# A change to a kernel

A Trainium2 kernel in raw Bass. Each change is traced through the code before it is run; then its result is given, and at the end why.

## The inputs

From the reference program:

~~~python
D_MODEL = 1024
BATCH = 1
SEQ = 256
DEPTH = 2
N_MIXERS = 2
N_HEADS = 8
HEAD_DIM = D_MODEL // N_HEADS
DIFF_HALF = HEAD_DIM // 2
MOBA_BLOCK = 256
MOBA_TOPK = 3
Q_BLOCK = 128
D_FF = -(-8 * D_MODEL // (3 * 256)) * 256
N_BUCKETS = 32
MAX_EXACT = N_BUCKETS // 2
MAX_DISTANCE = 2048
N_MOBA_LAYERS = (DEPTH + 1) // 2
N_DIFF_LAYERS = DEPTH // 2
RMS_EPS = 1e-6
NEG_INF = -1e30
DEPTH_2 = 1
D_MIX = D_MODEL
D_POOL = D_MIX // 2
D_LRU = D_MIX - D_POOL
POOL_WINDOWS = (2, 4, 8, 16)
N_POOL_GROUPS = len(POOL_WINDOWS)
POOL_GROUP_WIDTH = D_POOL // N_POOL_GROUPS
LRU_HEADS = 8
LRU_BLOCK = D_LRU // LRU_HEADS
CONV_WIDTH = 4
LRU_C = 8.0
D_FF_2 = 4 * D_MODEL
PLE_DIM = 256
D_IN_PROJ = D_POOL + D_LRU + D_LRU
_drawn_inputs = setup_inputs
def setup_inputs(seed=0):
    out = dict(first_inputs(seed))
    for name, value in second_inputs(seed + 1).items():
        if name != "x":
            out[name + "_2"] = value
    return out
def setup_inputs(seed=0):
    import zlib
    import numpy as np
    out = dict(_drawn_inputs(seed))
    spreads = {}
    factors = {'pool_b_2': 8.0,
     'pool_scale_2': 3.873,
     'conv_b_2': 8.0,
     'gate_a_b_2': 64.0,
     'gate_x_b_2': 64.0,
     'norm_ple_g_2': 36.693,
     'b_ple_gate_2': 200.0}
    for name, (base, spread) in spreads.items():
        noise = np.random.default_rng([zlib.crc32(name.encode()), seed]).standard_normal(out[name].shape)
        drawn = base * np.exp(spread * noise) if base else spread * noise
        out[name] = __import__('jax').numpy.asarray(drawn.astype(out[name].dtype))
    for name, factor in factors.items():
        out[name] = (out[name] * factor).astype(out[name].dtype)
    return out
~~~

## The kernel

This version passes the check below. Parts that the changes do not touch are left out, as marked.

~~~python
import math
from contextlib import ExitStack
import numpy as np
import concourse.bass as bass
from concourse import mybir
F32 = mybir.dt.float32
F32R = mybir.dt.float32r
BF16 = mybir.dt.bfloat16
ACT = mybir.ActivationFunctionType
ALU = mybir.AluOpType
AX_X = mybir.AxisListType.X
P = 128
D = 1024
KT = D // P
S = 256
ST = S // P
DEPTH = 2
HEADS = 8
HD = D // HEADS
HALF = HD // 2
D_FF = -(-8 * D // (3 * 256)) * 256
# ... lines 22 to 27 left out
D_MIX_HALF = D // 2
CT = D_MIX_HALF // P
POOL_WINDOWS = (2, 4, 8, 16)
MAX_WINDOW = max(POOL_WINDOWS)
# ... lines 32 to 39 left out
FF_CHUNKS = D_FF // 256
UP_CHUNKS = D_FF_2 // 256
PER_LAYER = 3 * PAIRS + KT // 2 + 3 * FF_CHUNKS
# ... lines 43 to 45 left out
MIX_IN = DEPTH * PER_LAYER
MIX_OUT = MIX_IN + 6
MLP = MIX_OUT + 4
PLE_PROJ = MLP + 2 * UP_CHUNKS
# ... lines 50 to 54 left out
MISC = 3
FF_ACC = [4, 5, 6, 7]
PROJ_BANKS = [1, 2, 4, 5]
OP_ACC = [0, 1, 2, 7]
ROW_C = 6 * DEPTH * KT
R_NORM, R_MIX, R_MLP, R_PLE, R_FINAL, R_PLE_B, R_CONV_W, R_CONV_B, R_GA_B = 0, 64, 72, 80, 88, 96, 104, 120, 124
# ... lines 61 to 64 left out
class Slab:
    def __init__(self, first, stride=0, i=0):
        self.first, self.stride, self.i = first, stride, i
    def __add__(self, k):
        return Slab(self.first + k, self.stride, self.i)
    @property
    def place(self):
        return self.first % RING
    @property
    def turn(self):
        return self.first // RING + (self.stride // RING) * self.i if self.stride else self.first // RING
    def plus(self, k):
        return self.first + k + self.stride * self.i if self.stride else self.first + k
# ... lines 78 to 93 left out
def build(nc, x, c, rel_bias, ada_w, ada_b, norm_g, moba_w_qkv, moba_w_o, diff_w_qkv, diff_w_o, diff_lambda,
# ... lines 95 to 97 left out
    V, A, T, G = nc.vector, nc.scalar, nc.tensor, nc.gpsimd
    ds = bass.ds
    LINE = 3 * P
    line_dram = nc.dram_tensor("bias_line", (HEADS, LINE), F32, kind="Internal").ap()
    with ExitStack() as ctx:
        def sb(name, shape, dt=F32):
            return ctx.enter_context(nc.sbuf_tensor(name, shape, dt))
        def sem(name):
            return ctx.enter_context(nc.semaphore(name))
# ... lines 107 to 111 left out
        xt = sb("xt", [P, KT, S])
        y = sb("y", [P, KT, S])
        sq = sb("sq", [P, 2, 2, S])
        h_hi = sb("h_hi", [P, KT, S], F32R)
        h_lo = sb("h_lo", [P, KT, S], F32R)
        o_hi = sb("o_hi", [P, KT, S], F32R)
        o_lo = sb("o_lo", [P, KT, S], F32R)
        silu_g = sb("silu_g", [P, 2, S])
        hid = sb("hid", [P, 2, S])
        hid_hi = sb("hid_hi", [P, 2, S], F32R)
        hid_lo = sb("hid_lo", [P, 2, S], F32R)
        qkv = sb("qkv", [P, 3, 2, S])
        bias = sb("bias", [P, HEADS, LINE])
# ... lines 125 to 127 left out
        tabB = sb("tabB", [P, P])
        tabC = sb("tabC", [P, 32])
        ident = sb("ident", [P, P])
        flip = sb("flip", [P, P])
        ones = sb("ones", [P, P])
        zeros = sb("zeros", [P, 512], BF16)
        c_act = sb("c_act", [P, KT])
        c_pair = sb("c_pair", [P, 2])
        mods = sb("mods", [P, 12, KT])
# ... lines 137 to 142 stand in the diff
        eps = sb("eps", [P, 1])
        lam_in = sb("lam_in", [P, 4, HALF])
        lam_prod = sb("lam_prod", [P, 2, HALF])
# ... lines 146 to 152 left out
        lruc = sb("lruc", [P, 8, CT])
# ... lines 154 to 160 left out
        xb, gate_r, gate_i, a_t, th, mult = (view(n) for n in range(6))
# ... lines 162 to 164 left out
        gelu_t = bflat[:, CT * S:2 * CT * S].rearrange("p (t s) -> p t s", t=CT)
        pool_d = bflat[:, 2 * CT * S:3 * CT * S].rearrange("p (t s) -> p t s", t=CT)
        PADW = MAX_WINDOW
        asum = ada_sum[:].rearrange("p a b -> p (a b)")
        win = [asum[:, n * 1280:n * 1280 + CT * (PADW + S)].rearrange("p (t s) -> p t s", t=CT) for n in range(2)]
        up = y[:].rearrange("p a b -> p (a b)")[:, 0:CT * (PADW + S)].rearrange("p (t s) -> p t s", t=CT)
        proj = bias[:].rearrange("p a b -> p (a b)")[:, 0:KT * S].rearrange("p (t s) -> p t s", t=KT)
        gate = silu_g
        out_tok = ada_raw[:, 0]
        x_tok = y[:].rearrange("p a b -> p (a b)").rearrange("p (t d) -> p t d", t=ST)
        ps = ctx.enter_context(nc.psum_tensor("ps", [P, 8, 512], F32))
        def acc(banks, t):
            return ps[:, banks[t // 2], (t % 2) * S:(t % 2) * S + S]
        slab_loaded = [sem(f"slab_loaded_{i}") for i in range(RING)]
        slab_hi, slab_lo, slab_done = sem("slab_hi"), sem("slab_lo"), sem("slab_done")
        first_mods = [sem(f"first_mods_{i}") for i in range(6)]
        ada_loaded = [sem(f"ada_loaded_{i}") for i in range(ADA_RING)]
        ada_acc, ada_zero, ada_reduced, mod_ready, gain_ready = (
            sem(n) for n in ("ada_acc", "ada_zero", "ada_reduced", "mod_ready", "gain_ready"))
        c_pair_ready = sem("c_pair_ready")
        rows_loaded, small_loaded, x_loaded = sem("rows_loaded"), sem("small_loaded"), sem("x_loaded")
        rowsA_loaded = sem("rowsA_loaded")
        ident_step, const_ready, diag_zero = sem("ident_step"), sem("const_ready"), sem("diag_zero")
        tab_turned, tab_ready, c_ready = sem("tab_turned"), sem("tab_ready"), sem("c_ready")
        rel_turned, rel_ready, line_zero, line_ready, line_stored, bias_loaded = (
            sem(n) for n in ("rel_turned", "rel_ready", "line_zero", "line_ready", "line_stored", "bias_loaded"))
        x_turned, x_ready, x_pool_ready, y_gained = (
            sem(n) for n in ("x_turned", "x_ready", "x_pool_ready", "y_gained"))
        sq_ready, sq_used, sum_done, rms_ready, rstd_ready = (
            sem(n) for n in ("sq_ready", "sq_used", "sum_done", "rms_ready", "rstd_ready"))
        h_norm, h_hi_ready, h_ready = sem("h_norm"), sem("h_hi_ready"), sem("h_ready")
        acc_done, y_scaled = sem("acc_done"), sem("y_scaled")
        qkv_out, s_done, s_biased, s_max, s_negmax, s_exp, s_rsum, s_mixed, p_ready = (
            sem(n) for n in ("qkv_out", "s_done", "s_biased", "s_max", "s_negmax", "s_exp", "s_rsum",
                             "s_mixed", "p_ready"))
        pt_done, pt_ready, pv_done, o_hi_ready, o_ready = (
            sem(n) for n in ("pt_done", "pt_ready", "pv_done", "o_hi_ready", "o_ready"))
        head_copied, head_sq, head_sum, head_rms, head_rstd, head_norm = (
            sem(n) for n in ("head_copied", "head_sq", "head_sum", "head_rms", "head_rstd", "head_norm"))
        silu_ready, hid_ready, hid_hi_ready, hid_lo_ready, acc_cleared = (
            sem(n) for n in ("silu_ready", "hid_ready", "hid_hi_ready", "hid_lo_ready", "acc_cleared"))
        relu_ready = sem("relu_ready")
        lam_step, lam_exp = sem("lam_step"), sem("lam_exp")
        lruc_exp, lruc_step = sem("lruc_exp"), sem("lruc_step")
        mix_out, conv_step, conv_done, gates_done, gates_out, lru_exp, lru_step, lru_mult, lru_scan = (
            sem(n) for n in ("mix_out", "conv_step", "conv_done", "gates_done", "gates_out", "lru_exp",
                             "lru_step", "lru_mult", "lru_scan"))
        pads_zero, pool_step, pool_done, pool_mm, pool_out, gelu_ready, lru_ready = (
            sem(n) for n in ("pads_zero", "pool_step", "pool_done", "pool_mm", "pool_out", "gelu_ready",
                             "lru_ready"))
        mix_hi, mix_ready = sem("mix_hi"), sem("mix_ready")
# ... lines 216 to 223 stand in the diff
        def first_mod_place(m):
            if 3 <= m < 6:
                return raw[:, m - 3].rearrange("p (k n) -> p k n", k=2), first_mods[m % 6]
            return ada_raw[:, (m + 1) % ADA_RING], first_mods[m % 6]
        def wait_x(engine, update, b):
            if 1 <= update <= 4:
                if b < 2:
                    engine.wait_ge(x_pool_ready, 2 * (update - 1) + b + 1)
                else:
                    engine.wait_ge(x_ready, 2 + 2 * update + b - 1)
            else:
                engine.wait_ge(x_ready, (4 * update if update == 0 else 4 * update - 8) + b + 1)
# ... lines 236 to 247 left out
        def _(sp):
# ... lines 249 to 259 left out
            def first_mod(m):
# ... lines 261 to 263 left out
                sp.dma_start(buffer, rows(ada_w[0][:, ds(m // 4 * D, D)], m % 4)).then_inc(done, 16)
# ... lines 265 to 329 left out
            for t in range(ST):
                sp.wait_ge(out_act, t + 1)
                sp.wait_ge(out_dve, t + 1)
                sp.dma_start(out[0, t * P:(t + 1) * P, :], out_tok[:, t]).then_inc(stored, 16)
            sp.wait_ge(stored, 16 * ST)
        @block.gpsimd
        def _(pool):
            def load_ada(l, kp, col, place, need):
                pool.wait_ge(ada_acc, need)
                pool.dma_start(ada_raw[:, place], rows(ada_w[l][:, ds(col, D)], kp)).then_inc(ada_loaded[place], 16)
            G.memset(ident[:], 0.0).then_inc(ident_step, 1)
# ... lines 341 to 356 left out
            for first, at, width in ((0, 0, S), (P, S, P)):
                src = bass.AP(line_dram.tensor, first, [[1, P], [LINE, HEADS], [1, width]])
                pool.dma_start(bias[:, :, at:at + width], src).then_inc(bias_loaded, 16)
# ... lines 360 to 365 left out
            def add_y_pairs(i):
                for b in range(2):
                    pair = slice(2 * b, 2 * b + 2)
                    pool.wait_ge(y_scaled, 4 * i + b + 1)
                    G.tensor_tensor(xt[:, pair], xt[:, pair], y[:, pair], ALU.add).then_inc(x_pool_ready, 1)
# ... lines 371 to 379 left out
            pool.wait_ge(o_ready, DEPTH * PAIRS)
# ... lines 381 to 384 left out
        def _(pe):
            def three(out_ap, hi_s, lo_s, hi_m, lo_m, start, stop):
                T.matmul(out_ap, hi_s, hi_m, start=start, stop=False, skip_group_check=True)
                T.matmul(out_ap, hi_s, lo_m, start=False, stop=False, skip_group_check=True)
                return T.matmul(out_ap, lo_s, hi_m, start=False, stop=stop, skip_group_check=True)
            def col_slab(n, h_base=None, norm=None):
                pe.wait_ge(slab_lo, n.plus(1))
                wh, wl = as_cols(w_hi[:, n.place]), as_cols(w_lo[:, n.place])
                for k in range(KT):
                    if h_base is not None:
                        pe.wait_ge(h_ready, h_base + k + 1)
                    for o in range(2):
                        cs = slice(o * P, o * P + P)
                        last = three(ps[:, n.place, o * S:(o + 1) * S], wh[:, k, cs], wl[:, k, cs],
                                     h_hi[:, k], h_lo[:, k], k == 0 and o == 0, k == KT - 1)
# ... lines 400 to 408 stand in the diff
                for k in range(KT):
                    for t in range(ST):
                        ts = slice(t * P, t * P + P)
                        last = three(ps[:, n.place, t * 256:(t + 1) * 256], h_hi[:, k, ts], h_lo[:, k, ts],
                                     wh[:, k], wl[:, k], k == 0 and t == 0, k == KT - 1)
                last.then_inc(slab_done, 1)
            def row_slab(n, banks, hi, lo, first, final, norm=None):
                pe.wait_ge(slab_lo, n.plus(1))
                wh, wl = as_rows(w_hi[:, n.place]), as_rows(w_lo[:, n.place])
                for t in range(KT):
                    cs = slice(t * P, t * P + P)
                    for k in range(2):
                        last = three(acc(banks, t), wh[:, k, cs], wl[:, k, cs], hi[:, k], lo[:, k],
                                     first and k == 0 and t % 2 == 0, final and k == 1)
                    if final and t % 2 == 1 and t < KT - 1:
                        last.then_inc(acc_done, 1)
                        if norm is not None and t > 1:
                            sum_pair(norm, t // 2 - 1)
                last.then_inc(slab_done, 1)
# ... lines 428 to 437 stand in the diff
                for b in range(KT // 2):
                    sum_pair(norm, b)
            def reduce_mods(bank, slots, first=0):
                for s in range(first, slots):
                    for t in range(KT):
                        last = T.matmul(ps[:, bank, s * KT + t:s * KT + t + 1], ada_sum[:, s, t * P:(t + 1) * P],
                                        ones[:, 0:1], start=True, stop=True)
                last.then_inc(ada_reduced, 1)
            def clear_acc(banks):
                for b in banks:
                    T.matmul(ps[:, b], zeros[:, 0:P], zeros[:], start=True, stop=True, skip_group_check=True)
# ... lines 449 to 464 left out
            T.transpose(ps[:, 2, 0:P], rowsB, ident[:]).then_inc(tab_turned, 1)
# ... lines 466 to 476 left out
            pe.wait_ge(rms_ready, 1)
# ... lines 478 to 483 left out
            for l in range(DEPTH):
# ... lines 485 to 523 left out
                def pair(j, n, first):
# ... lines 525 to 542 left out
                for j in range(KT // 2):
# ... lines 544 to 554 left out
                    js = slice(2 * j, 2 * j + 2)
# ... lines 556 to 568 left out
                with pe.Fori(0, (FF_CHUNKS - 1) // 2) as i:
                    for c2 in range(2):
                        n = Slab(FFN[l] + 2 + 3 * c2, 6, i)
                        pe.wait_ge(hid_ready, i * 2 + (FF_CHUNKS * l + c2 + 1))
# ... lines 573 to 582 left out
                if l == 0:
                    sum_squares(4)
            hb = 8 * 4
            for s in range(4):
                if s == 3:
                    pe.wait_ge(mix_out, 1)
                col_slab(Slab(MIX_IN + s), hb if s == 0 else None, 8 if s == 0 else None)
            pe.wait_ge(conv_done, 1)
            pe.wait_ge(late_loaded, 16 * N_LATE)
            pe.wait_ge(y_gained, 16)
            for g in range(2):
                for t in range(CT):
# ... lines 595 to 619 stand in the diff
                    pe.wait_ge(relu_ready, i * 3 + (c3 + 1))
                    col_slab(n)
                    pe.wait_ge(hid_lo_ready, i * 3 + (H0 + c3 + 1))
                    row_slab(n + 1, FF_ACC, hid_hi[:], hid_lo[:], False, False)
            for o in range(2):
                for t in range(ST):
                    last = T.transpose(ps[:, MISC, o * S + t * P:o * S + (t + 1) * P], p_in[:, t, o * P:(o + 1) * P],
                                       ident[:])
# ... lines 628 to 650 stand in the diff
                if n.first >= N_SLABS:
                    return
                act.wait_ge(slab_loaded[n.place], n.turn * 16 + 16)
                if n.stride or n.first >= RING:
                    act.wait_ge(slab_done, n.plus(1 - RING))
                A.activation(w_hi[:, n.place], raw[:, n.place], ACT.Copy).then_inc(slab_hi, 1)
            def norm(k, src, wait, after=None):
                A.preload_act_table(ACT.Sqrt)
                for b in range(KT // 2):
                    wait(b)
                    if 4 * k + b >= 2:
                        act.wait_ge(sq_used, 4 * k + b - 1)
                    A.activation(sq[:, b % 2], src(b), ACT.Square).then_inc(sq_ready, 1)
                    if after:
                        after(b)
                act.wait_ge(sq_used, 4 * k + 4)
                A.activation(rms[:], ps[:, MISC, 0:S], ACT.Sqrt, bias=eps[:, 0:1], scale=1.0 / D)\
                    .then_inc(rms_ready, 1)
            def norm_x(k, update):
                norm(k, lambda b: xt[:, 2 * b:2 * b + 2], lambda b: wait_x(act, update, b))
            def norm_y(k, i, banks, slab, gains, gains_done):
                def gained(b):
                    if b == 0:
                        act.wait_ge(gain_ready, gains_done)
                    for t in (2 * b, 2 * b + 1):
                        last = A.activation(y[:, t], acc(banks, t), ACT.Copy, scale=gains[:, t:t + 1])
                    last.then_inc(y_gained, 1)
                def complete(b):
                    if b < 3:
                        act.wait_ge(acc_done, 3 * i + b + 1)
# ... lines 681 to 693 stand in the diff
                act.wait_ge(sq_used, 4 * k + 4)
                A.activation(rms[:], ps[:, MISC, 0:S], ACT.Sqrt, bias=eps[:, 0:1], scale=1.0 / D)\
                    .then_inc(rms_ready, 1)
            def h_high(i, shift):
                for t in range(KT):
                    act.wait_ge(h_norm, 8 * i + t + 1)
                    if shift is None:
                        A.activation(h_hi[:, t], y[:, t], ACT.Copy).then_inc(h_hi_ready, 1)
                    else:
                        A.activation(h_hi[:, t], y[:, t], ACT.Identity, bias=mods[:, shift, t:t + 1])\
# ... lines 704 to 706 left out
            for b in range(4):
                act.wait_ge(x_turned, b + 1)
                A.activation(xt[:, 2 * b:2 * b + 2], ps[:, 4 + b], ACT.Copy).then_inc(x_ready, 1)
            act.wait_ge(const_ready, 3)
            norm_x(0, 0)
            for b, bank in enumerate(FLIP_BANKS):
                act.wait_ge(bias_turned, b + 1)
                A.activation(bias_flat[:, b * 512:(b + 1) * 512], ps[:, bank], ACT.Copy).then_inc(bias_ready, 1)
# ... lines 715 to 717 left out
            for l in range(DEPTH):
                units = 1 + l
                def exps(pairs):
                    act.wait_ge(s_negmax, pairs)
                    for u in range(2 * units):
                        A.activation(prob[:, u, 0:S], prob[:, u, 0:S], ACT.Exp, bias=maxes[:, 0, u:u + 1],
                                     accum_out=sums[:, 0, u:u + 1])
                        last = A.activation(prob[:, u, S:S + P], prob[:, u, S:S + P], ACT.Exp,
                                            bias=maxes[:, 1, u:u + 1], accum_out=sums[:, 1, u:u + 1])
                    last.then_inc(s_exp, 1)
                def copy_turned(pairs):
                    act.wait_ge(pt_done, pairs)
                    A.activation(pt[:], ps[:, 5:7, 0:LINE], ACT.Copy).then_inc(pt_ready, 1)
                def heads_out(pairs, at):
                    act.wait_ge(pv_done, pairs)
                    if l == 0:
                        A.activation(o_hi[:, at], ps[:, MISC], ACT.Copy).then_inc(o_hi_ready, 1)
                    else:
                        act.wait_ge(o_ready, pairs - 1)
                        A.activation(hid[:], ps[:, MISC], ACT.Copy).then_inc(head_copied, 1)
                        A.activation(silu_g[:], ps[:, MISC], ACT.Square).then_inc(head_sq, 1)
# ... lines 739 to 742 left out
                def heads_hi(j, at):
                    act.wait_ge(head_norm, j)
                    A.activation(o_hi[:, at], hid[:], ACT.Copy).then_inc(o_hi_ready, 1)
                def pair(j, n, first):
                    pairs = j + PAIRS * l
                    split_hi(n + 2)
                    act.wait_ge(slab_done, n.plus(1))
# ... lines 750 to 752 left out
                    act.wait_ge(slab_done, n.plus(2))
                    A.activation(qkv[:, 1], ps[:, (n + 1).place], ACT.Copy).then_inc(qkv_out, 1)
# ... lines 755 to 761 left out
                    act.wait_ge(slab_done, n.plus(3))
                    A.activation(qkv[:, 2], ps[:, (n + 2).place], ACT.Copy).then_inc(qkv_out, 1)
# ... lines 764 to 782 left out
                def gated(n, chunk):
                    act.wait_ge(slab_done, n.plus(1))
                    A.activation(silu_g[:], ps[:, n.place], ACT.Silu).then_inc(silu_ready, 1)
                def hidden_hi(chunk):
                    act.wait_ge(hid_ready, chunk)
                    A.activation(hid_hi[:], hid[:], ACT.Copy).then_inc(hid_hi_ready, 1)
# ... lines 789 to 794 left out
                with act.Fori(0, (FF_CHUNKS - 1) // 2) as i:
                    for c2 in range(2):
# ... lines 797 to 800 left out
                        split_hi(n + 4)
                        act.wait_ge(slab_done, n.plus(3))
                        hidden_hi(i * 2 + (FF_CHUNKS * l + c2 + 2))
                split_hi(Slab(FFN[l] + 3 * FF_CHUNKS + 1))
                norm_y(3 + 4 * l, 2 * l + 1, FF_ACC, FFN[l] + 3 * FF_CHUNKS - 1, gain[:, 4 * l + 3], 4 + 4 * l)
                if l == 0:
                    norm_x(4, 2)
                    h_high(2, 6 + SH_A)
                    act.wait_ge(lam_step, 2)
                    A.activation(lam_s[:, 2:4], lam_s[:, 0:2], ACT.Exp).then_inc(lam_exp, 1)
# ... lines 811 to 818 stand in the diff
                for t in range(CT):
                    b = tabB[:, R_GA_B + t:R_GA_B + t + 1] if g == 0 else tabC[:, R_GX_B + t:R_GX_B + t + 1]
                    last = A.activation(dst[:, t], ps[:, 4 + 2 * g + t // 2, (t % 2) * S:(t % 2) * S + S],
                                        ACT.Sigmoid, bias=b)
# ... lines 823 to 826 left out
            for t in range(CT):
                A.activation(a_t[:, t], gate_r[:, t], ACT.Exp, scale=lruc[:, 7, t:t + 1])
                last = A.activation(th[:, t], gate_r[:, t], ACT.Tanh, scale=lruc[:, 7, t:t + 1])
# ... lines 830 to 849 stand in the diff
                act.wait_ge(hid_lo_ready, chunk - 1)
# ... lines 851 to 858 stand in the diff
                    n = Slab(MLP + 1 + 2 * c3, 6, i)
                    split_hi(n + 2)
                    split_hi(n + 3)
                    act.wait_ge(slab_done, n.plus(2))
# ... lines 863 to 870 stand in the diff
                        act.wait_ge(acc_done, 3 * 6 + b + 1)
# ... lines 872 to 879 stand in the diff
                for o in range(2):
                    t = 2 * j + o
# ... lines 882 to 891 stand in the diff
                if n.first >= N_SLABS:
                    return
                dve.wait_ge(slab_hi, n.plus(1))
                V.tensor_tensor(w_lo[:, n.place], raw[:, n.place], w_hi[:, n.place].bitcast(F32),
                                ALU.subtract).then_inc(slab_lo, 1)
            def ada(m, place, count, slot, scalars, fresh, buffer=None, loaded=None):
                buffer = ada_raw[:, place] if buffer is None else buffer
# ... lines 899 to 927 left out
            def inverse_rms(k):
                dve.wait_ge(rms_ready, k + 1)
                V.reciprocal(rstd[:], rms[:]).then_inc(rstd_ready, 1)
                dve.wait_ge(rstd_ready, k + 1)
# ... lines 932 to 959 left out
            def bank_done(b, sums, slab):
                if b < 3:
                    dve.wait_ge(acc_done, 3 * sums + b + 1)
                else:
                    dve.wait_ge(slab_done, slab + 1)
            def add_y(k, i):
                inverse_rms(k)
                for b in range(4):
                    pair = slice(2 * b, 2 * b + 2)
                    dve.wait_ge(y_gained, 4 * i + b + 1)
                    V.tensor_tensor(y[:, pair], y[:, pair], rstd_pair, ALU.mult).then_inc(y_scaled, 1)
                    if b > 1:
                        dve.wait_ge(y_scaled, 4 * i + b + 1)
                        V.tensor_tensor(xt[:, pair], xt[:, pair], y[:, pair], ALU.add).then_inc(x_ready, 1)
            def add_acc(sums, banks, slab, i, gains):
                for b in range(4):
                    bank_done(b, sums, slab)
                    V.tensor_tensor(xt[:, 2 * b:2 * b + 2], xt[:, 2 * b:2 * b + 2],
                                    ps[:, banks[b]].rearrange("p (o s) -> p o s", o=2), ALU.add)\
                        .then_inc(x_ready, 1)
                    if b:
                        raw_low(i, 2 * b - 2, gains)
                        raw_low(i, 2 * b - 1, gains)
                raw_low(i, 6, gains)
                raw_low(i, 7, gains)
            V.memset(ones[:], 1.0).then_inc(const_ready, 1)
            V.memset(zeros[:], 0.0).then_inc(const_ready, 1)
            V.memset(eps[:], EPS).then_inc(const_ready, 1)
# ... lines 988 to 992 left out
            for m in range(8):
                if m == 4:
                    dve.wait_ge(tab_turned, 2)
                    V.tensor_copy(tabB[:], ps[:, 2, 0:P]).then_inc(tab_ready, 1)
# ... lines 997 to 1009 left out
            for l in range(DEPTH):
# ... lines 1011 to 1034 left out
                def normalised(pairs, j):
                    U = 2 * units
                    dve.wait_ge(s_exp, pairs)
                    V.reciprocal(rsums[:, :, 0:U], sums[:, :, 0:U]).then_inc(s_rsum, 1)
# ... lines 1039 to 1063 left out
                def heads_low(pairs, at):
                    dve.wait_ge(o_hi_ready, pairs)
                    if l == 0:
                        V.tensor_tensor(o_lo[:, at], ps[:, MISC].rearrange("p (h s) -> p h s", h=2),
                                        o_hi[:, at].bitcast(F32), ALU.subtract).then_inc(o_ready, 1)
# ... lines 1069 to 1071 left out
                def heads_normalised(j):
                    dve.wait_ge(head_rms, j)
                    V.reciprocal(sq[:, 1], sq[:, 0]).then_inc(head_rstd, 1)
# ... lines 1075 to 1077 left out
                def pair(j, n, first):
# ... lines 1079 to 1129 left out
                def hidden(n, chunk):
                    dve.wait_ge(silu_ready, chunk)
                    dve.wait_ge(slab_done, n.plus(2))
# ... lines 1133 to 1175 left out
                if l == 0:
# ... lines 1177 to 1180 left out
                    V.tensor_scalar(lruc[:, 0], tabC[:, R_L:R_L + CT], -1.0, None, ALU.mult).then_inc(lruc_step, 1)
# ... lines 1182 to 1185 left out
                    V.tensor_tensor(lruc[:, 1], tabC[:, R_L:R_L + CT], lruc[:, 0], ALU.min).then_inc(lruc_step, 1)
                    dve.wait_ge(gain_ready, 7)
                add_y(3 + 4 * l, 2 * l + 1)
                if l == 0:
                    h_input(4, 2, gain[:, 4], 6 + SH_A)
                    dve.wait_ge(lam_exp, 1)
                    V.tensor_tensor(lam_s[:, 0:1], lam_s[:, 3:4], lam_s[:, 2:3], ALU.subtract).then_inc(lam_step, 1)
# ... lines 1193 to 1211 left out
                    step(V.tensor_scalar(lruc[:, 6], tabC[:, R_L:R_L + CT], 0.0, LRU_C, ALU.min, ALU.mult))
                    step(V.scalar_tensor_tensor(out=lruc[:, 7], in0=q, scalar=-2.0 * LRU_C, in1=lruc[:, 6],
                                                op0=ALU.mult, op1=ALU.add))
                    assert done[0] == LRUC_STEPS
                else:
                    for t in range(KT):
# ... lines 1218 to 1224 stand in the diff
                dve.wait_ge(slab_done, MIX_IN + s + 1)
# ... lines 1226 to 1232 stand in the diff
                        w = tabB[:, R_CONV_W + k * CT + t:R_CONV_W + k * CT + t + 1]
                        if k == 0:
                            last = V.tensor_scalar(xb[:, t], ul[:, t, 0:S], w, tabB[:, R_CONV_B + t:R_CONV_B + t + 1],
                                                   ALU.mult, ALU.add)
                        else:
                            last = V.scalar_tensor_tensor(out=xb[:, t], in0=ul[:, t, k:k + S], scalar=w,
                                                          in1=xb[:, t], op0=ALU.mult, op1=ALU.add)
                        last.then_inc(conv_step, 1)
# ... lines 1241 to 1254 stand in the diff
            dve.wait_ge(mix_out, 4)
            src = up
            for g in range(len(POOL_WINDOWS)):
                dst, lag = win[g % 2], 1 << g
                V.tensor_tensor(dst[:, g:CT, PADW:], src[:, g:CT, PADW:], src[:, g:CT, PADW - lag:PADW - lag + S],
# ... lines 1260 to 1266 stand in the diff
                                       in1=up[:, g, PADW + w:], op0=ALU.mult, op1=ALU.subtract)
            for g, w in enumerate(POOL_WINDOWS):
                last = V.tensor_tensor(pool_d[:, g, 0:w], win[g % 2][:, g, PADW:PADW + w], inv_t[:, 0:w], ALU.mult)
            last.then_inc(pool_step, 1)
            dve.wait_ge(pool_step, 5)
            for g, w in enumerate(POOL_WINDOWS):
                last = V.tensor_tensor(pool_d[:, g, 0:w], pool_d[:, g, 0:w], up[:, g, PADW:PADW + w], ALU.subtract)
# ... lines 1274 to 1314 stand in the diff
                dve.wait_ge(hid_ready, chunk - 1)
                V.scalar_tensor_tensor(out=silu_g[:], in0=bank(n), scalar=0.0, in1=rstd_pair, op0=ALU.max,
                                       op1=ALU.mult).then_inc(relu_ready, 1)
            def squared_lo(chunk):
                dve.wait_ge(hid_hi_ready, chunk)
                V.tensor_tensor(hid_lo[:], hid[:], hid_hi[:].bitcast(F32), ALU.subtract).then_inc(hid_lo_ready, 1)
            n = Slab(MLP)
            split_lo(n + 2)
            inverse_rms(9)
            rectified(n, H0 + 1)
            squared_lo(H0 + 1)
            with dve.Fori(0, (UP_CHUNKS - 1) // 3) as i:
                for c3 in range(3):
                    n = Slab(MLP + 1 + 2 * c3, 6, i)
                    split_lo(n + 2)
                    rectified(n, i * 3 + (H0 + c3 + 2))
                    split_lo(n + 3)
# ... lines 1332 to 1338 stand in the diff
            inverse_rms(10)
            split_lo(Slab(PLE_GATE + 2))
            dve.wait_ge(proj_out, 4)
            for j in range(4):
                js = slice(2 * j, 2 * j + 2)
                dve.wait_ge(slab_done, PLE_GATE + j + 1)
                if j:
                    dve.wait_ge(gate_mixed, j)
                V.tensor_tensor(gate[:], bank(Slab(PLE_GATE + j)), rstd_pair, ALU.mult).then_inc(gate_scaled, 1)
                dve.wait_ge(gate_out, j + 1)
                V.tensor_tensor(proj[:, js], gate[:], proj[:, js], ALU.mult).then_inc(gate_mixed, 1)
# ... lines 1350 to 1362 stand in the diff
        'gate_x_b_2', 'lru_L_2', 'w_out_2', 'norm_mlp_g_2', 'w_up_2', 'w_down_2', 'norm_ple_g_2',
        'w_ple_gate_2', 'b_ple_gate_2', 'w_ple_proj_2', 'norm_final_g_2']
def kernel(**inputs):
# ... lines 1366 to 1376 left out
~~~

## The check

Each version is built for the chip and then run in the instruction-level simulator with its race detector on. The run must end, and the outputs must be finite and agree with the reference within bounds. A version can fail by a data race, a semaphore race, a deadlock, NaN or inf, wrong values, a read of memory that it has not written, or a refusal by the build. The simulator fills memory that was never written with NaN and refuses most reads of bytes that still belong to an earlier tile. The race detector takes semaphore waits and drains, with what follows from them, as order. Queue order serves between TensorE's matmuls and transposes, except in the row-tile case below; on another engine it does not order a compute instruction's write after an earlier compute instruction's read, whatever the distance. It also counts as data races, when nothing orders them, two engines on one PSUM bank and 32-partition quadrant, reads included; two matmuls from different row tiles of one tiling mode into one bank and quadrant; and two Pool instructions in which different Q7 cores both read or both write the same 16 partitions, the cores being counted from each operand's start partition. A wait on an engine's compute instruction covers its earlier compute instructions. Most reads of SBUF or PSUM bytes last written under another tensor's name are refused, padding included.

## Change 1, to the kernel above

~~~diff
--- before.py
+++ after.py
@@ -137,6 +137,7 @@
         gain = sb("gain", [P, 4 * DEPTH, KT])
         rms = sb("rms", [P, S])
         rstd = sb("rstd", [P, S])
+        rstd_tok = sb("rstd_tok", [P, ST])
         maxes = sb("maxes", [P, 2, 4])
         sums = sb("sums", [P, 2, 4])
         rsums = sb("rsums", [P, 2, 4])
@@ -216,8 +217,8 @@
         p_turned, p_hi_ready, p_lo_ready = (sem(n) for n in ("p_turned", "p_hi_ready", "p_lo_ready"))
         proj_out, gate_scaled, gate_out, gate_mixed = (
             sem(n) for n in ("proj_out", "gate_scaled", "gate_out", "gate_mixed"))
-        final_ready, final_turned, final_out, stored = (
-            sem(n) for n in ("final_ready", "final_turned", "final_out", "stored"))
+        final_ready, final_turned, rms_turned, stored = (
+            sem(n) for n in ("final_ready", "final_turned", "rms_turned", "stored"))
         out_act, out_dve, lru_in, inv_ready, rel_loaded, late_loaded = (
             sem(n) for n in ("out_act", "out_dve", "lru_in", "inv_ready", "rel_loaded", "late_loaded"))
         lam_loaded, bias_turned, bias_ready = sem("lam_loaded"), sem("bias_turned"), sem("bias_ready")
@@ -400,9 +401,9 @@
                     if k == KT - 1:
                         last.then_inc(slab_done, 1)
                     if norm is not None and k in (3, 5, 7):
-                        sum_pair(norm, (k - 3) // 2)
+                        sum_pair(norm, (k - 3) // 2, y)
                 if norm is not None:
-                    sum_pair(norm, 3)
+                    sum_pair(norm, 3, y)
             def v_slab(n):
                 pe.wait_ge(slab_lo, n.plus(1))
                 wh, wl = as_cols(w_hi[:, n.place]), as_cols(w_lo[:, n.place])
@@ -428,10 +429,11 @@
                 if norm is not None:
                     sum_pair(norm, 2)
                     sum_pair(norm, 3)
-            def sum_pair(norm, b):
+            def sum_pair(norm, b, squares=None):
                 pe.wait_ge(sq_ready, 4 * norm + b + 1)
                 for o in range(2):
-                    last = T.matmul(ps[:, MISC, 0:S], ones[:], sq[:, b % 2, o], start=b == 0 and o == 0,
+                    tile = sq[:, b % 2, o] if squares is None else squares[:, 2 * b + o]
+                    last = T.matmul(ps[:, MISC, 0:S], ones[:], tile, start=b == 0 and o == 0,
                                     stop=b == 3 and o == 1, skip_group_check=True)
                 last.then_inc(sq_used, 1)
             def sum_squares(norm):
@@ -595,25 +597,25 @@
                     last = T.matmul(ps[:, 4 + 2 * g + t // 2, (t % 2) * S:(t % 2) * S + S], small_w[:, g, t],
                                     xb[:, t], start=True, stop=True)
                 last.then_inc(gates_done, 1)
-            pe.wait_ge(mix_out, 3)
+            pe.wait_ge(mix_out, 2)
             col_slab(Slab(MIX_IN + 4))
-            col_slab(Slab(MIX_IN + 5))
             pe.wait_ge(pool_done, 1)
             pe.wait_ge(gates_out, 2)
             for t in range(CT):
                 last = T.matmul(ps[:, 4 + t // 2, (t % 2) * S:(t % 2) * S + S], small_w[:, 2, t], pool_d[:, t],
                                 start=True, stop=True)
             last.then_inc(pool_mm, 1)
+            pe.wait_ge(mix_out, 3)
+            col_slab(Slab(MIX_IN + 5))
             pe.wait_ge(gates_out, 4)
-            pe.wait_ge(mix_out, 6)
             for j in range(KT // 2):
                 pe.wait_ge(mix_ready, j // 2 + 1)
                 js = slice(2 * j, 2 * j + 2)
-                row_slab(Slab(MIX_OUT + j), OP_ACC, o_hi[:, js], o_lo[:, js], j == 0, j == 3)
+                row_slab(Slab(MIX_OUT + j), FF_ACC, o_hi[:, js], o_lo[:, js], j == 0, j == 3)
+            H0 = DEPTH * FF_CHUNKS
+            col_slab(Slab(MLP), 8 * 5, 9)
             wait_x(pe, 5, 3)
             clear_acc(FF_ACC)
-            H0 = DEPTH * FF_CHUNKS
-            col_slab(Slab(MLP), 8 * 5, 9)
             with pe.Fori(0, (UP_CHUNKS - 1) // 3) as i:
                 for c3 in range(3):
                     n = Slab(MLP + 1 + 2 * c3, 6, i)
@@ -628,23 +630,33 @@
             last.then_inc(p_turned, 1)
             pe.wait_ge(hid_lo_ready, H0 + UP_CHUNKS)
             row_slab(Slab(MLP + 2 * UP_CHUNKS - 1), FF_ACC, hid_hi[:], hid_lo[:], False, True)
+            pe.wait_ge(p_lo_ready, 1)
             wait_x(pe, 6, 1)
-            pe.wait_ge(p_lo_ready, 1)
-            row_slab(Slab(PLE_PROJ), PROJ_BANKS, hid_hi[:], hid_lo[:], True, True)
+            row_slab(Slab(PLE_PROJ), PROJ_BANKS, o_hi[:, 0:2], o_lo[:, 0:2], True, True)
+            def finish_pair(b):
+                if b == 0:
+                    pe.wait_ge(rms_ready, 11)
+                sum_pair(11, b)
+                pe.wait_ge(final_ready, b + 1)
+                for t in range(ST):
+                    for f in range(2 * b, 2 * b + 2):
+                        last = T.transpose(ps[:, 4 + 2 * t + f // 4, f % 4 * P:(f % 4 + 1) * P],
+                                           y[:, f, t * P:(t + 1) * P], ident[:])
+                last.then_inc(final_turned, 1)
             for j in range(4):
                 if j == 1:
                     pe.wait_ge(proj_out, 4)
                 if j == 3:
                     pe.wait_ge(gate_scaled, 1)
                 col_slab(Slab(PLE_GATE + j), 8 * 6 if j == 0 else None, 10 if j == 0 else None)
-            sum_squares(11)
-            for half in range(2):
-                pe.wait_ge(final_ready, 4 * half + 4)
-                for t in range(ST):
-                    for f in range(4):
-                        last = T.transpose(ps[:, 4 + 2 * t + half, f * P:(f + 1) * P],
-                                           y[:, 4 * half + f, t * P:(t + 1) * P], ident[:])
-                    last.then_inc(final_turned, 1)
+                if j:
+                    finish_pair(j - 1)
+            finish_pair(3)
+            pe.wait_ge(rms_ready, 12)
+            for t in range(ST):
+                last = T.matmul(ps[:, MISC, S + t:S + t + 1], rms[:, t * P:(t + 1) * P], ident[:, 0:1], start=True,
+                                stop=True)
+            last.then_inc(rms_turned, 1)
         @block.scalar
         def _(act):
             def split_hi(n):
@@ -681,13 +693,14 @@
                     else:
                         act.wait_ge(slab_done, slab + 1)
                 norm(k, lambda b: ps[:, banks[b]].rearrange("p (o s) -> p o s", o=2), complete, gained)
-            def raw_input(k, update, i, gains, before_root=None):
+            def raw_input(k, update, i, gains, ahead, before_root=None):
                 for b in range(KT // 2):
                     wait_x(act, update, b)
                     for t in (2 * b, 2 * b + 1):
                         A.activation(h_hi[:, t], xt[:, t], ACT.Copy, scale=gains[:, t:t + 1]).then_inc(h_hi_ready, 1)
-                    act.wait_ge(sq_used, 4 * k + b - 1)
-                    A.activation(sq[:, b % 2], xt[:, 2 * b:2 * b + 2], ACT.Square).then_inc(sq_ready, 1)
+                    pair = slice(2 * b, 2 * b + 2)
+                    A.activation(y[:, pair], xt[:, pair], ACT.Square).then_inc(sq_ready, 1)
+                split_hi(ahead)
                 if before_root:
                     before_root()
                 A.preload_act_table(ACT.Sqrt)
@@ -811,8 +824,8 @@
                     act.wait_ge(lruc_step, 2)
                     A.activation(lruc[:, 2], lruc[:, 1], ACT.Exp).then_inc(lruc_exp, 1)
             n = Slab(MIX_IN)
-            raw_input(8, 4, 4, tabB[:, R_MIX:R_MIX + KT])
-            for s in range(2, 7):
+            raw_input(8, 4, 4, tabB[:, R_MIX:R_MIX + KT], n + 2)
+            for s in range(3, 7):
                 split_hi(n + s)
             for g, dst in enumerate((gate_r, gate_i)):
                 act.wait_ge(gates_done, g + 1)
@@ -830,20 +843,20 @@
             last.then_inc(lru_exp, 1)
             act.wait_ge(lru_step, 2)
             A.activation(mult[:], th[:], ACT.Sqrt, scale=-1.0).then_inc(lru_mult, 1)
+            act.wait_ge(pool_out, 1)
+            A.activation(o_hi[:, 0:CT], pool_d[:], ACT.Copy).then_inc(mix_hi, 1)
             split_hi(n + 7)
             for half in range(2):
                 act.wait_ge(mix_out, 5 + half)
                 g2 = gelu_t[:, 2 * half:2 * half + 2]
                 A.activation(g2, g2, ACT.Gelu_apprx_tanh).then_inc(gelu_ready, 1)
             split_hi(n + 8)
-            act.wait_ge(pool_out, 1)
-            A.activation(o_hi[:, 0:CT], pool_d[:], ACT.Copy).then_inc(mix_hi, 1)
-            split_hi(n + 9)
             act.wait_ge(lru_ready, 1)
             A.activation(o_hi[:, CT:2 * CT], lru_h[:], ACT.Copy).then_inc(mix_hi, 1)
+            split_hi(n + 9)
             split_hi(n + 10)
             split_hi(n + 11)
-            raw_input(9, 5, 5, tabB[:, R_MLP:R_MLP + KT])
+            raw_input(9, 5, 5, tabB[:, R_MLP:R_MLP + KT], Slab(MLP + 2))
             H0 = DEPTH * FF_CHUNKS
             def squared(chunk):
                 act.wait_ge(relu_ready, chunk - H0)
@@ -851,8 +864,6 @@
                 A.activation(hid[:], silu_g[:], ACT.Square).then_inc(hid_ready, 1)
                 act.wait_ge(hid_ready, chunk)
                 A.activation(hid_hi[:], hid[:], ACT.Copy).then_inc(hid_hi_ready, 1)
-            n = Slab(MLP)
-            split_hi(n + 2)
             squared(H0 + 1)
             with act.Fori(0, (UP_CHUNKS - 1) // 3) as i:
                 for c3 in range(3):
@@ -863,8 +874,7 @@
                     squared(i * 3 + (H0 + c3 + 2))
             split_hi(Slab(MLP + 2 * UP_CHUNKS + 1))
             act.wait_ge(p_turned, 1)
-            act.wait_ge(slab_done, MLP + 2 * UP_CHUNKS)
-            A.activation(hid_hi[:], ps[:, MISC], ACT.Copy).then_inc(p_hi_ready, 1)
+            A.activation(o_hi[:, 0:2], ps[:, MISC], ACT.Copy).then_inc(p_hi_ready, 1)
             def projection_out():
                 for b, bank in enumerate(PROJ_BANKS):
                     if b < 3:
@@ -872,8 +882,7 @@
                     else:
                         act.wait_ge(slab_done, PLE_PROJ + 1)
                     A.activation(proj[:, 2 * b:2 * b + 2], ps[:, bank], ACT.Copy).then_inc(proj_out, 1)
-            raw_input(10, 6, 6, tabB[:, R_PLE:R_PLE + KT], projection_out)
-            split_hi(Slab(PLE_PROJ + 2))
+            raw_input(10, 6, 6, tabB[:, R_PLE:R_PLE + KT], Slab(PLE_PROJ + 2), projection_out)
             split_hi(Slab(PLE_GATE + 2))
             for j in range(4):
                 act.wait_ge(gate_scaled, j + 1)
@@ -882,10 +891,24 @@
                     last = A.activation(gate[:, o], gate[:, o], ACT.Sigmoid, bias=tabB[:, R_PLE_B + t:R_PLE_B + t + 1])
                 last.then_inc(gate_out, 1)
                 split_hi(Slab(PLE_GATE + j + 3))
-            norm_x(11, 7)
+                if j == 3:
+                    A.preload_act_table(ACT.Sqrt)
+                wait_x(act, 7, j)
+                if j >= 2:
+                    act.wait_ge(sq_used, 4 * 11 + j - 1)
+                A.activation(sq[:, j % 2], xt[:, 2 * j:2 * j + 2], ACT.Square).then_inc(sq_ready, 1)
+                if j == 0:
+                    act.wait_ge(sq_used, 4 * 11)
+                for t in (2 * j, 2 * j + 1):
+                    last = A.activation(y[:, t], xt[:, t], ACT.Copy, scale=tabB[:, R_FINAL + t:R_FINAL + t + 1])
+                last.then_inc(final_ready, 1)
+            act.wait_ge(sq_used, 4 * 12)
+            A.activation(rms[:], ps[:, MISC, 0:S], ACT.Sqrt, bias=eps[:, 0:1], scale=1.0 / D).then_inc(rms_ready, 1)
+            act.wait_ge(final_turned, 4)
+            act.wait_ge(rstd_ready, 13)
             for t in range(ST):
-                act.wait_ge(final_turned, t + 1)
-                A.activation(out_tok[:, t, 0:512], ps[:, 4 + 2 * t], ACT.Copy).then_inc(out_act, 1)
+                A.activation(out_tok[:, t, 0:512], ps[:, 4 + 2 * t], ACT.Copy, scale=rstd_tok[:, t:t + 1])\
+                    .then_inc(out_act, 1)
         @block.vector
         def _(dve):
             def split_lo(n):
@@ -1218,7 +1241,6 @@
                         raw_low(4, t, tabB[:, R_MIX:R_MIX + KT])
             n = Slab(MIX_IN)
             V.memset(ul[:, :, 0:PADC], 0.0).then_inc(pads_zero, 1)
-            V.memset(up[:, :, 0:PADW], 0.0).then_inc(pads_zero, 1)
             V.memset(win[0][:, :, 0:PADW], 0.0)
             V.memset(win[1][:, :, 0:PADW], 0.0).then_inc(pads_zero, 1)
             def branch(s, dst):
@@ -1226,7 +1248,7 @@
                 V.tensor_tensor(dst, bank(n + s), rstd_pair, ALU.mult).then_inc(mix_out, 1)
             split_lo(n + 2)
             inverse_rms(8)
-            split_lo(n + 3)
+            V.memset(up[:, :, 0:PADW], 0.0).then_inc(pads_zero, 1)
             def conv(t0, steps):
                 for k in range(CONV):
                     for t in (t0, t0 + 1):
@@ -1241,14 +1263,15 @@
                     if k < CONV - 1:
                         dve.wait_ge(conv_step, steps + 2 * k + 2)
             branch(0, ul[:, 0:2, PADC:PADC + S])
+            split_lo(n + 3)
             branch(1, ul[:, 2:4, PADC:PADC + S])
             dve.wait_ge(pads_zero, 3)
             dve.wait_ge(mix_out, 2)
             conv(0, 0)
             conv(2, 2 * CONV)
-            split_lo(n + 4)
             dve.wait_ge(conv_step, 4 * CONV)
             V.memset(lruc[:, 0], 0.0).then_inc(conv_done, 1)
+            split_lo(n + 4)
             split_lo(n + 5)
             branch(2, up[:, 0:2, PADW:PADW + S])
             branch(3, up[:, 2:4, PADW:PADW + S])
@@ -1260,7 +1283,6 @@
                                 ALU.add).then_inc(pool_step, 1)
                 dve.wait_ge(pool_step, g + 1)
                 src = dst
-            split_lo(n + 6)
             dve.wait_ge(inv_ready, 1)
             for g, w in enumerate(POOL_WINDOWS):
                 V.scalar_tensor_tensor(out=pool_d[:, g, w:S], in0=win[g % 2][:, g, PADW + w:], scalar=1.0 / w,
@@ -1274,41 +1296,42 @@
             last.then_inc(pool_done, 1)
             dve.wait_ge(gates_out, 4)
             V.tensor_tensor(gate_i[:], gate_i[:], xb[:], ALU.mult).then_inc(lru_in, 1)
+            split_lo(n + 6)
             dve.wait_ge(lru_exp, 1)
             V.tensor_tensor(mult[:], a_t[:], a_t[:], ALU.mult).then_inc(lru_step, 1)
             dve.wait_ge(lru_step, 1)
             V.scalar_tensor_tensor(out=th[:], in0=mult[:], scalar=1.0, in1=th[:], op0=ALU.add, op1=ALU.mult)\
                 .then_inc(lru_step, 1)
-            split_lo(n + 7)
-            dve.wait_ge(lru_mult, 1)
-            V.memset(mult[:, :, 0:1], 1.0).then_inc(lru_in, 1)
-            dve.wait_ge(lru_in, 2)
-            V.tensor_tensor(gate_i[:], gate_i[:], mult[:], ALU.mult).then_inc(lru_in, 1)
+            branch(4, gelu_t[:, 0:2])
             dve.wait_ge(pool_mm, 1)
             for t in range(CT):
                 last = V.tensor_scalar(pool_d[:, t], ps[:, 4 + t // 2, (t % 2) * S:(t % 2) * S + S],
                                        tabC[:, R_POOL_B + t:R_POOL_B + t + 1], tabC[:, R_POOL_S + t:R_POOL_S + t + 1],
                                        ALU.add, ALU.mult)
             last.then_inc(pool_out, 1)
+            dve.wait_ge(lru_mult, 1)
+            V.memset(mult[:, :, 0:1], 1.0).then_inc(lru_in, 1)
+            dve.wait_ge(lru_in, 2)
+            V.tensor_tensor(gate_i[:], gate_i[:], mult[:], ALU.mult).then_inc(lru_in, 1)
+            dve.wait_ge(mix_hi, 1)
+            V.tensor_tensor(o_lo[:, 0:CT], pool_d[:], o_hi[:, 0:CT].bitcast(F32), ALU.subtract).then_inc(mix_ready, 1)
             dve.wait_ge(lru_in, 3)
             for t in range(CT):
                 last = V.tensor_tensor_scan(lru_h[:, t], a_t[:, t], gate_i[:, t], 0.0, ALU.mult, ALU.add)
             last.then_inc(lru_scan, 1)
-            branch(4, gelu_t[:, 0:2])
+            split_lo(n + 7)
             branch(5, gelu_t[:, 2:4])
             split_lo(n + 8)
-            dve.wait_ge(mix_hi, 1)
-            V.tensor_tensor(o_lo[:, 0:CT], pool_d[:], o_hi[:, 0:CT].bitcast(F32), ALU.subtract).then_inc(mix_ready, 1)
             dve.wait_ge(gelu_ready, 2)
             dve.wait_ge(lru_scan, 1)
             V.tensor_tensor(lru_h[:], lru_h[:], gelu_t[:], ALU.mult).then_inc(lru_ready, 1)
-            split_lo(n + 9)
             dve.wait_ge(mix_hi, 2)
             V.tensor_tensor(o_lo[:, CT:2 * CT], lru_h[:], o_hi[:, CT:2 * CT].bitcast(F32), ALU.subtract)\
                 .then_inc(mix_ready, 1)
+            split_lo(n + 9)
             split_lo(n + 10)
             split_lo(n + 11)
-            add_acc(4, OP_ACC, MIX_OUT + 3, 5, tabB[:, R_MLP:R_MLP + KT])
+            add_acc(4, FF_ACC, MIX_OUT + 3, 5, tabB[:, R_MLP:R_MLP + KT])
             H0 = DEPTH * FF_CHUNKS
             def rectified(n, chunk):
                 dve.wait_ge(slab_done, n.plus(1))
@@ -1332,7 +1355,7 @@
                     squared_lo(i * 3 + (H0 + c3 + 2))
             split_lo(Slab(MLP + 2 * UP_CHUNKS + 1))
             dve.wait_ge(p_hi_ready, 1)
-            V.tensor_tensor(hid_lo[:], ps[:, MISC].rearrange("p (o s) -> p o s", o=2), hid_hi[:].bitcast(F32),
+            V.tensor_tensor(o_lo[:, 0:2], ps[:, MISC].rearrange("p (o s) -> p o s", o=2), o_hi[:, 0:2].bitcast(F32),
                             ALU.subtract).then_inc(p_lo_ready, 1)
             add_acc(5, FF_ACC, MLP + 2 * UP_CHUNKS - 1, 6, tabB[:, R_PLE:R_PLE + KT])
             split_lo(Slab(PLE_PROJ + 2))
@@ -1350,13 +1373,12 @@
                 dve.wait_ge(gate_mixed, j + 1)
                 V.tensor_tensor(xt[:, js], xt[:, js], proj[:, js], ALU.add).then_inc(x_ready, 1)
                 split_lo(Slab(PLE_GATE + j + 3))
-            inverse_rms(11)
-            for t in range(KT):
-                V.scalar_tensor_tensor(out=y[:, t], in0=xt[:, t], scalar=tabB[:, R_FINAL + t:R_FINAL + t + 1],
-                                       in1=rstd[:], op0=ALU.mult, op1=ALU.mult).then_inc(final_ready, 1)
+            dve.wait_ge(rms_turned, 1)
+            V.reciprocal(rstd_tok[:], ps[:, MISC, S:S + ST]).then_inc(rstd_ready, 1)
+            dve.wait_ge(rstd_ready, 13)
             for t in range(ST):
-                dve.wait_ge(final_turned, t + 3)
-                V.tensor_copy(out_tok[:, t, 512:1024], ps[:, 5 + 2 * t]).then_inc(out_dve, 1)
+                V.tensor_scalar(out_tok[:, t, 512:1024], ps[:, 5 + 2 * t], rstd_tok[:, t:t + 1], None, ALU.mult)\
+                    .then_inc(out_dve, 1)
 _INS = ['x', 'c', 'rel_bias', 'ada_w', 'ada_b', 'norm_g', 'moba_w_qkv', 'moba_w_o', 'diff_w_qkv', 'diff_w_o',
         'diff_lambda', 'diff_subln_g', 'ffn_w_in', 'ffn_w_out', 'p_2', 'norm_mix_g_2', 'w_in_2', 'pool_w_2',
         'pool_b_2', 'pool_scale_2', 'conv_w_2', 'conv_b_2', 'gate_a_w_2', 'gate_a_b_2', 'gate_x_w_2',
~~~

### Trace

1. Hunks in order.
- New SBUF tensor `rstd_tok` [P, 2].
- `final_out` becomes `rms_turned`.
- `col_slab` sums squares from `y`; `sum_pair` gains `squares`.
- PE mixer: `mix_out` waits are redistributed, the pool matmul precedes slab MIX_IN+5, and MIX_OUT accumulates in banks 4-7. Slab MLP now precedes `clear_acc`.
- PE tail: PLE_PROJ reads `o_hi/o_lo[:, 0:2]`, `finish_pair` interleaves sums and transposes, and a matmul turns `rms`.
- `raw_input` squares into `y` and takes `ahead`.
- Act: the `split_hi` order changes, the pool half goes out earlier, p goes to `o_hi`, and the tail scales by R_FINAL, then by `rstd_tok`.
- DVE: the `up` pad memset moves, `split_lo` and `branch` calls are reordered, `add_acc(4, FF_ACC, ...)`, p low goes to `o_lo`, and the tail uses `rstd_ready`.

2. Slab numbers. FF_CHUNKS is 11, and with four pairs PER_LAYER is 12+4+33=49. So MIX_IN=98, MIX_OUT=104, MLP=108, PLE_PROJ=140 and PLE_GATE=141. RING's line is left out; banks 0-2 with MISC=3 point to RING=3, used below. Places: slab 98 in 2, 99 in 0, 100 in 1, 101 in 2, 102 in 0, 103 in 1, 108 in 0, 141 in 0.

3. Does any slab drop out of the split order? Act does n+2 inside `raw_input(8)`, n+3..n+6, n+7, n+8, n+9, n+10, n+11, then MLP+2=n+12 inside `raw_input(9)`, and the loop starts at MLP+3. DVE does n+2, n+3, ..., n+11, then MLP+2. Both are complete and ascending. At the end, 141 is followed by PLE_PROJ+2=142, then PLE_GATE+2=143.

4. Is `y` free when squares land in it? For k=8, `wait_x(act, 4, b)` waits `x_pool_ready` 7 and 8, then `x_ready` 11 and 12; each is the add that last read that pair of `y`. For k=9, `up` lies in `y`; `x_ready` 13 comes from DVE's `add_acc`, later than all reads of `up`. For k=10, Act itself waited `sq_used` 40. The pad memset of `up` would overwrite squares, but it now follows `inverse_rms(8)`, whose `rms_ready` 9 follows `sq_used` 36. Closed, with `pads_zero` still reaching 3 before `dve.wait_ge(pads_zero, 3)`.

5. Are PE's ring banks drained? Slab 102 overwrites bank 0, held by slab 99, read by `branch(1)`, which is `mix_out` 2. Slab 103 overwrites bank 1, held by slab 100, which is `mix_out` 3. Slab 108 reuses bank 0 from slab 102; `mix_ready` 2 is a later DVE instruction than branches 4 and 5, so it covers them.

6. Do MIX_OUT sums in banks 4-7 collide? Gate results there are read by Act (`gates_out` 4), and pool results in 4 and 5 by DVE before `pool_out`. PE waits for `gates_out` 4 and `mix_ready` 1, and the latter comes after `pool_out` on DVE. `clear_acc(FF_ACC)` follows `wait_x(pe, 5, 3)`, i.e. `x_ready` 16, when all four banks have been added. Drained.

7. Does the mixer deadlock? DVE `branch(4)` needs slab 102, which needs n+4's low part, issued before branch 2. `pool_mm` needs only `pool_done` and gates. Act then gives `mix_hi` 1, splits n+7, and waits `mix_out` 5 (already given) and 6. DVE reaches `branch(5)` after `split_lo(n + 7)`, whose high part precedes Act's `mix_out` waits. Split n+9 needs slab 104, which needs n+6 and `mix_ready` 1. Splits n+10 and n+11 need slabs 105 and 106, which need n+7, n+8 and `mix_ready` 2, all earlier. No cycle.

8. p in `o_hi/o_lo`: the MIX_OUT readers finished before the `slab_done` waits already passed. MISC holds p until `p_lo_ready` 1, which PE awaits before PLE_PROJ and before sum 10. Banks 4 and 5 are released by `wait_x(pe, 6, 1)`, `x_ready` 18.

9. `finish_pair`: b=0 and 1 write banks 4 and 6; b=2 and 3 write banks 5 and 7. Projection banks are copied before `pe.wait_ge(proj_out, 4)` at j==1; 6 and 7 were added before the last `h_ready`. MISC is safe after `rms_ready` 11. Act's `sq` reuse at j=2 waits `sq_used` 45, given by `finish_pair(0)` after gate slab 1, which needs slab 142 only. At j=3 it waits 46, from `finish_pair(1)` after gate slab 2. This progresses.

10. Is the turned `rms` right? The matmul gives sum over k of rms[k, tP+m]·ident[k, 0] = rms[0, tP+m], and rows of `rms` agree, coming from a ones matmul. The second `start=True` clears bits only; the PSUM page of the Trainium skill says the data stays. The new operands, DVE and Act reading PSUM with a [P,1] scale, are legal.

11. Do the tail's counts meet? PE waits `rms_ready` 12: one per norm, k=0..11, consistent with `dve.wait_ge(rms_ready, k + 1)`. Now `rstd_ready`. `inverse_rms(k)` issues `V.reciprocal(rstd[:], rms[:]).then_inc(rstd_ready, 1)` then `dve.wait_ge(rstd_ready, k + 1)`. k=0 gives 1, k=5 gives 6, k=10 gives 11. `inverse_rms(11)` is removed. The replacement, `V.reciprocal(rstd_tok[:], ps[:, MISC, S:S + ST]).then_inc(rstd_ready, 1)`, brings it to 12. The next line is `dve.wait_ge(rstd_ready, 13)`, and Act has `act.wait_ge(rstd_ready, 13)`.

12. Could an unseen line supply the missing increment? Some calls are in left-out lines. An extra increment before k=10 would let the wait for 11 pass before that reciprocal finished, and DVE would then read `rstd` unordered. The passing version therefore requires exactly 11 there. Between `inverse_rms(10)` and the new reciprocal the DVE lines are printed, and none increments it; the head norms use `head_rstd`. The count stops at 12.

13. Consequence: DVE stops before its two `tensor_scalar` stores, Act stops before its two copies, `out_act` and `out_dve` stay 0, and SP waits at `sp.wait_ge(out_act, t + 1)` for ever.

14. Weighing: the mixer reordering, the `y` reuse and the bank moves close. The unreachable 13 is met on every schedule, after everything else has run. The forecast is a hang at the tail. The remaining doubt is an increment of `rstd_ready` in an unseen line.

Verdict before the run: it deadlocks (chance of passing: 5 in 100).

### Result

The version deadlocked.

~~~text
DeadlockException: Deadlock detected!
simulate(): machine quiescent with 9 timeline(s) still parked — deadlock:
  The program has branches, so an instruction said to be still to come may never run.
  Core 0: DVE is stuck at I-6234 (TensorScalarPtr, kernel.py:1380): rstd_ready (Sem145) is 12 and must be >= 13. Everything found on this core that adds to it has run; DVE I-6232 (Reciprocal, kernel.py:1377) is the last in program order.
  Core 0: ACT is stuck at I-5082 (Activation, kernel.py:910): rstd_ready (Sem145) is 12 and must be >= 13. Everything found on this core that adds to it has run; DVE I-6232 (Reciprocal, kernel.py:1377) is the last in program order.
  Core 0: SP is stuck at I-364 (EventSemaphore, just before kernel.py:334): out_act (Sem210) is 0 and must be >= 1. ACT I-5082 (Activation, kernel.py:910) would add 1, but ACT is stuck at it; 1 more instruction would add to it.
  Core 0: PL is stuck at I-6250 (EventSemaphore, just after kernel.py:371): barrier_Pool_Activation_PE_DVE_SP_gather (Sem96) is 1 and must be >= 4. SP I-6247 (Drain, just after kernel.py:334) would add 1, but comes 5 instructions after I-364, where SP is stuck; 2 more instructions would add to it.
  Core 0: PE is stuck at I-6244 (EventSemaphore, just after kernel.py:657): barrier_Pool_Activa
~~~

## Trying a fix

Steps 11 to 13 found this fault: eleven `inverse_rms` calls plus the new reciprocal leave `rstd_ready` (Sem145) at 12, while DVE at I-6234 and ACT at I-5082 want 13; SP's `out_act` 0 follows. Both waits need 12.

~~~diff
--- before.py
+++ after.py
@@ -906,5 +906,5 @@
             A.activation(rms[:], ps[:, MISC, 0:S], ACT.Sqrt, bias=eps[:, 0:1], scale=1.0 / D).then_inc(rms_ready, 1)
             act.wait_ge(final_turned, 4)
-            act.wait_ge(rstd_ready, 13)
+            act.wait_ge(rstd_ready, 12)
             for t in range(ST):
                 A.activation(out_tok[:, t, 0:512], ps[:, 4 + 2 * t], ACT.Copy, scale=rstd_tok[:, t:t + 1])\
@@ -1376,5 +1376,5 @@
             dve.wait_ge(rms_turned, 1)
             V.reciprocal(rstd_tok[:], ps[:, MISC, S:S + ST]).then_inc(rstd_ready, 1)
-            dve.wait_ge(rstd_ready, 13)
+            dve.wait_ge(rstd_ready, 12)
             for t in range(ST):
                 V.tensor_scalar(out_tok[:, t, 512:1024], ps[:, 5 + 2 * t], rstd_tok[:, t:t + 1], None, ALU.mult)\
~~~

The twelfth increment is the reciprocal into `rstd_tok`, so a wait for 12 passes only after it and still orders both readers. DVE's `rms_turned` and Act's `final_turned` 4 already cover the transposes, and the two engines read different banks. What remains is whatever the stop hid: the output copies, the stores and the comparison with the reference, with `rms` turned by a matmul. Nothing printed there looks wrong, so a pass is likely. Chance of passing: 92 in 100.

The patched version passed the check.

The run confirms that both waits end at 12, that the output copies and stores finish and that the values agree; it was not made on a chip. The patch cures the fault: each reader still waits for the reciprocal into `rstd_tok`. It undoes no part of the change and gives up no overlap. No other printed wait asks for a count of `rstd_ready` that is out of reach.

## Why change 1 failed

A wait for at least a count ends only when that count is reached; the code and the message show it. Before the change, `inverse_rms(11)` took the twelfth increment and waited for `k + 1`, which is 12. The new reciprocal takes that same place. A chip would hang in the same way, since no instruction is left to raise the semaphore; not run there.

The trace in hindsight. The forecast of a hang was right. Step 11 decided it, with the count of 11 after `inverse_rms(10)` and 12 after the new reciprocal. Step 12 met the doubt about unseen increments by reasoning from the passing version's wait for 11, and the message settles it with "Everything found on this core that adds to it has run". Step 13's chain to `out_act` is also in the message.

Step 14 judged that the rest of the change closes, and the patched version's pass agrees. Steps 2, 5 and 7 rest on RING = 3, whose line is left out; the verdict does not use it. Two uses of "only" are false: in step 7 the pool matmul also comes behind slab MIX_IN+4 in PE's queue, with its wait for `mix_out` 2, and in step 9 gate slab 1 also waits for `proj_out` 4. Neither closes a cycle.

To carry over. When a change adds, removes or replaces an increment of a counting semaphore, or adds a wait on it, recount from the first increment on what each wait affected can reach, and compare it with the count asked for in every engine that waits.
